# A change to a kernel

A Trainium2 kernel in Tile for eight cores. Each change is traced through the code before it is run; then its result is given, and at the end why.

## The inputs

From the reference program:

~~~python
D_MODEL = 1024
BATCH = 1
SEQ = 256
DEPTH = 2
CHUNK = 64
MEM_LEN = 256
D_MIX = D_MODEL
D_POOL = D_MIX // 4
D_SCONV = (D_MIX - D_POOL) // 2
D_CONF = D_MIX - D_POOL - D_SCONV
POOL_WINDOWS = (2, 4, 8, 16)
N_POOL_GROUPS = len(POOL_WINDOWS)
POOL_GROUP = D_POOL // N_POOL_GROUPS
SCONV_WIDTH = 3
CONF_WIDTH = 31
SPLITS = (D_POOL, D_POOL + D_SCONV, D_POOL + 2 * D_SCONV, D_POOL + 3 * D_SCONV,
          D_POOL + 3 * D_SCONV + D_CONF)
D_IN = D_POOL + 3 * D_SCONV + 2 * D_CONF
N_MEM_HEADS = 4
MEM_HEAD_DIM = D_MODEL // N_MEM_HEADS
D_FF = 2816
N_EXPERTS = 8
TOP_K = 2
D_FF_EXPERT = 3584
N_DENSE = (DEPTH + 1) // 2
N_MOE = DEPTH // 2
EPS = 1e-6
kernel_name = "hybrid_pool_sconv_conformer_moe_trunk"
_drawn_inputs = setup_float32
def setup_float32(seed: int = 0) -> dict:
    key = jax.random.key(0)
    ks = jax.random.split(key, 32)
    def nrm(k, shape, scale):
        return jax.random.normal(k, shape, dtype=jnp.float32) * scale
    def gain(k, shape):
        return 1.0 + 0.1 * jax.random.normal(k, shape, dtype=jnp.float32)
    L = DEPTH
    return {
        'x': nrm(ks[0], (BATCH, SEQ, D_MODEL), 1.0),
        'mem': nrm(ks[1], (BATCH, MEM_LEN, D_MODEL), 1.0),
        'mix_norm_g': gain(ks[2], (L, D_MODEL)),
        'w_in': nrm(ks[3], (L, D_MODEL, D_IN), D_MODEL ** -0.5),
        'pool_w': nrm(ks[4], (L, N_POOL_GROUPS, POOL_GROUP, POOL_GROUP), POOL_GROUP ** -0.5),
        'pool_scale': gain(ks[5], (L, D_POOL)),
        'sconv_w': nrm(ks[6], (L, SCONV_WIDTH, D_SCONV), SCONV_WIDTH ** -0.5),
        'conf_w': nrm(ks[7], (L, CONF_WIDTH, D_CONF), CONF_WIDTH ** -0.5),
        'conf_b': nrm(ks[8], (L, D_CONF), 0.02),
        'conf_ln_g': gain(ks[9], (L, D_CONF)),
        'conf_ln_b': nrm(ks[10], (L, D_CONF), 0.02),
        'group_norm_g': gain(ks[11], (L, D_MIX)),
        'w_out': nrm(ks[12], (L, D_MIX, D_MODEL), D_MIX ** -0.5),
        'mem_norm_g': gain(ks[13], (D_MODEL,)),
        'w_mem_kv': nrm(ks[14], (D_MODEL, 2 * D_MODEL), D_MODEL ** -0.5),
        'xattn_norm_g': gain(ks[15], (L, D_MODEL)),
        'w_q': nrm(ks[16], (L, D_MODEL, D_MODEL), D_MODEL ** -0.5),
        'w_o': nrm(ks[17], (L, D_MODEL, D_MODEL), D_MODEL ** -0.5),
        'ffn_norm_g': gain(ks[18], (L, D_MODEL)),
        'w_gu_dense': nrm(ks[19], (N_DENSE, D_MODEL, 2 * D_FF), D_MODEL ** -0.5),
        'w_down_dense': nrm(ks[20], (N_DENSE, D_FF, D_MODEL), D_FF ** -0.5),
        'w_router': nrm(ks[21], (N_MOE, D_MODEL, N_EXPERTS), D_MODEL ** -0.5),
        'w_gu_moe': nrm(ks[22], (N_MOE, N_EXPERTS, D_MODEL, 2 * D_FF_EXPERT), D_MODEL ** -0.5),
        'w_down_moe': nrm(ks[23], (N_MOE, N_EXPERTS, D_FF_EXPERT, D_MODEL), D_FF_EXPERT ** -0.5),
        'final_norm_g': gain(ks[24], (D_MODEL,)),
    }
def setup_float32(seed=0):
    import zlib
    import numpy as np
    out = dict(_drawn_inputs(seed))
    spreads = {}
    factors = {'xattn_norm_g': 2.779}
    for name, (base, spread) in spreads.items():
        noise = np.random.default_rng([zlib.crc32(name.encode()), seed]).standard_normal(out[name].shape)
        drawn = base * np.exp(spread * noise) if base else spread * noise
        out[name] = __import__('jax').numpy.asarray(drawn.astype(out[name].dtype))
    for name, factor in factors.items():
        out[name] = (out[name] * factor).astype(out[name].dtype)
    return out
def setup_inputs():
    return {k: jnp.asarray(v).astype(jnp.bfloat16) for k, v in setup_float32(0).items()}
~~~

## The kernel

This version passes the check below. Parts that the changes do not touch are left out, as marked.

~~~python
import contextlib
import numpy as np
import concourse.bass as bass
import concourse.tile as tile
from concourse import mybir
BF = mybir.dt.bfloat16
F32 = mybir.dt.float32
ACT = mybir.ActivationFunctionType
ALU = mybir.AluOpType
AX = mybir.AxisListType
G8 = [list(range(8))]
M8 = ("core_a", "core_b", "hbm")
EPS = 1e-6
D, T = 1024, 256
FF = 2816
FE = 3584
KB = 1024
WINDOW = 6
S_MAIN = 96
S_MORE = ((96, 128), (224, 32))
def input_shard_spec():
    return {
# ... lines 23 to 35 left out
NCB = 128 + 128 + 128 + 256 + 2
def _consts_bf():
    ident = np.eye(128, dtype=np.float32)
    tri = np.triu(np.ones((128, 128), np.float32), 1)
    ones = np.ones((128, 128), np.float32)
    iota = np.tile(np.arange(256, dtype=np.float32)[None, :], (128, 1))
    ind1 = np.zeros((128, 2), np.float32)
    ind1[64:96, 0] = 1.0
    ind1[0:48, 1] = 1.0
    return np.concatenate([ident, tri, ones, iota, ind1], axis=1)
def _pool_mats():
    m = np.zeros((4, 128, 2, 256), np.float32)
    for g, w in enumerate((2, 4, 8, 16)):
        a = np.zeros((256, 256), np.float32)
        for t in range(256):
            lo = max(0, t - w + 1)
            a[lo:t + 1, t] = 1.0 / min(t + 1, w)
            a[t, t] -= 1.0
        m[g] = a.reshape(2, 128, 256).transpose(1, 0, 2)
    return m
def kernel(tc, ins, outs):
    import ml_dtypes
# ... lines 58 to 61 left out
    ET = mybir.EngineType
    with tc.sbuf_pool(name="pp", bufs=1) as pp, tc.sbuf_pool(name="big", bufs=1) as big, \
            tc.psum_pool(name="ps", bufs=5) as psp, \
            tc.manual_schedule(engines={ET.PE, ET.Activation, ET.DVE}), contextlib.ExitStack() as stack:
        V, A, PE, P_ = nc.vector, nc.scalar, nc.tensor, nc.gpsimd
        tt, stt, ts = V.tensor_tensor, V.scalar_tensor_tensor, V.tensor_scalar
        act, mm = A.activation, PE.matmul
        def ps(shape, dt=F32, name="ps"):
            return psp.tile(shape, dt, name=name, tag="ps", bufs=5)
        def pl_(shape, dt=F32, name="pl"):
            return psp.tile(shape, dt, name=name, tag="lg", bufs=2)
        class Region:
            def __init__(self, base, size):
                self.base, self.size, self.cur = base, size, 0
            def reset(self, cur=0):
                self.cur = cur
            def __call__(self, shape, dt, name):
                n = int(np.prod(shape[1:])) * (4 if dt == F32 else 2)
                n = (n + 31) // 32 * 32
                assert self.cur + n <= self.size, (name, self.cur, n, self.size)
                t = big.tile(shape, dt, name=name, offset=self.base + self.cur)
                self.cur += n
                return t
        RA = Region(0, 80 * KB)
        RD = Region(112 * KB, 40 * KB)
        W = Region(152 * KB, 16 * KB)
        A.preload_act_table_set("natural_log_exp_and_others")
        CB = pp.tile([128, NCB], BF, name="CB")
        IDT = pp.tile([128, 128], BF, name="IDT")
        CF = pp.tile([128, 2], F32, name="CF")
        V.memset(CF[:, 0:1], EPS)
        V.memset(CF[:, 1:2], -float(np.log(16.0)))
        ident, tri, ones = IDT[:], CB[:, 128:256], CB[:, 256:384]
        iota, ind1 = CB[:, 384:640], CB[0:96, 640:642]
        epsc = CF[:, 0:1]
        wz = RA([128, 512], BF, "wz")
        V.memset(wz[:], 0.0)
        wmp = psp.tile([128, 512], F32, name="wmp", tag="wm", bufs=1)
        def warm(n, w=None):
            w = CB[:, 128:640] if w is None else w
            for _ in range(n):
                mm(wmp[:], w[:, 0:128], w, start=True, stop=True)
        bulk = []
        def wrow(dst, src):
            i = nc.sync.dma_start(dst, src)
            if len(bulk) >= WINDOW + 8:
                tc.add_manual_dep(i.ins, bulk[-WINDOW].ins.name,
                                  mybir.DependencyInfo(mybir.DependencyClass.Sync, mybir.DependencyReason.DATA),
                                  reason="bounds the bytes queued ahead of an exchange")
            bulk.append(i)
        xt = RA([128, 2, D], BF, "xt")
        for n in range(2):
            wrow(xt[:, n, :], ins["x"][0, n * 128:(n + 1) * 128, :])
        xn = RA([128, 2, D], BF, "xn")
        VR = RA([64, 128], BF, "VR")
        VA = RA([8, 128], BF, "VA")
        CW = RA([62, 384], BF, "CW")
        CFB = [R([1, 384], BF, f"CFB{l}") for l, R in ((0, RA), (1, RD))]
        A.dma_start(IDT[:], cstb[:, 0:128])
        A.dma_start(CW[:], ins["conf_w"][:, :, :].rearrange("l k c -> (l k) c"))
        V.memset(VR[:], 0.0)
        hpad = RA([128, 8, 288], BF, "hpad")
        V.memset(hpad[:, :, 0:32], 0.0)
        xalls = [pp.tile([128, 8, 288], BF, name=f"xall{i}") for i in range(2)]
        for t in xalls:
            V.memset(t[:, :, 0:32], 0.0)
        rx0 = pp.tile([128, 8, 256], BF, name="rx0")
        rx1 = pp.tile([128, 8, 256], BF, name="rx1")
        S8s = [pp.tile([128, 8, 2], F32, name=f"S8{i}") for i in range(2)]
        S16 = pp.tile([128, 8, 4], F32, name="S16")
        yc_all = pp.tile([128, 8, 96], BF, name="yc_all")
        cc = stack.enter_context(tc.collective(
            replica_groups=G8, sems=22,
            shared_outs=[xalls[0][:, :, 32:288], xalls[1][:, :, 32:288], rx0[:], rx1[:], S8s[0][:], S8s[1][:], S16[:], yc_all[:]]))
        sems = list(cc.sems)
        rbp = pp.tile([128, 288], F32, name="rbp")
        V.memset(rbp[:, 0:32], 0.0)
        P_.dma_start(VA[:], ins["mix_norm_g"][0:1, :].rearrange("l (k p) -> (l k) p", p=128))
        P_.dma_start(CB[:, 128:NCB], cstb[:, 128:NCB])
        rows = {}
        nrow = [0]
        def vrow(key, ap, n, c0=0, w=128, eng=None, at=None):
            r = nrow[0] if at is None else at
            (eng or P_).dma_start(VR[r:r + n, c0:c0 + w], ap)
            if at is None:
                rows[key] = r
                nrow[0] += n
        vrow("memg", ins["mem_norm_g"][:].rearrange("(k p) -> k p", p=128), 8)
        vrow("lng", ins["conf_ln_g"][:, :].rearrange("l (k p) -> (l k) p", p=128), 6)
        vrow("lnb", ins["conf_ln_b"][:, :].rearrange("l (k p) -> (l k) p", p=128), 6)
        for l in range(2):
            P_.dma_start(CFB[l][:], ins["conf_b"][l:l + 1, :])
        vrow("xag", ins["xattn_norm_g"][:, :], 2)
        vrow("ffg", ins["ffn_norm_g"][:, :], 2)
        vrow("fing", ins["final_norm_g"][:].rearrange("(o p) -> o p", o=1), 1)
        vrow("scw", ins["sconv_w"][:, :, :].rearrange("l k c -> (l k) c"), 6, 0, 48)
        vrow("psc", ins["pool_scale"][:, :], 2, 64, 32)
# ... lines 159 to 162 left out
        def load_wc(l, R):
            w = ins["w_in"][l, :, :].rearrange("(k p) c -> p k c", p=128)
            Wc[l] = []
            for k2 in range(4):
                t = R([128, 2, 768], BF, f"wc{l}{k2}")
                if l == 0:
                    wrow(t[:], w[:, 2 * k2:2 * k2 + 2, 1408:2176])
                else:
                    for i in range(2):
                        wrow(t[:, i, :], w[:, 2 * k2 + i, 1408:2176])
                Wc[l].append(t)
        def load_wab(l, R):
            w = ins["w_in"][l, :, :].rearrange("(k p) c -> p k c", p=128)
            Wab[l] = R([128, 8, 144], BF, f"wab{l}")
            for i, base in enumerate((256, 640, 1024)):
                wrow(Wab[l][:, :, 48 * i:48 * i + 48], w[:, :, bass.ds(sp_pid * 48 + base, 48)])
            Wp[l] = R([128, 8, 64], BF, f"wp{l}")
            wrow(Wp[l][:], w[:, :, bass.ds((sp_pid // 2) * 64, 64)])
            PW[l] = R([64, 32], BF, f"pw{l}")
            wrow(PW[l][:], ins["pool_w"][l, 0, :, :])
        def load_out(l, R):
            wo = ins["w_out"][l, :, :]
            Woc[l] = R([128, 3, 128], BF, f"woc{l}")
            wrow(Woc[l][:], wo[640:1024, :].rearrange("(k p) c -> p k c", p=128))
            Woab[l] = R([96, 8, 128], BF, f"woab{l}")
            wrow(Woab[l][0:48, :, :], wo[256:640, :].rearrange("(r p) c -> p r c", p=48))
            wrow(Woab[l][64:96, :, :], wo[0:256, :].rearrange("(r p) c -> p r c", p=32))
        def load_attn(l, R):
            Wq[l] = R([128, 8, 256], BF, f"wq{l}")
            for k in range(0, 8, 2):
                wrow(Wq[l][:, k:k + 2, :], ins["w_q"][l, k * 128:(k + 2) * 128, :].rearrange("(k p) c -> p k c", p=128))
            Wo[l] = R([128, 8, 128], BF, f"wo{l}")
            for k in range(0, 8, 4):
                wrow(Wo[l][:, k:k + 4, :], ins["w_o"][l, k * 128:(k + 4) * 128, :].rearrange("(k p) c -> p k c", p=128))
        load_wc(0, RA)
        sp_pid = nc.sync.partition_id()
        dv_pid = V.partition_id()
        dv_half = V.snap(dv_pid % 2)
        pe_pid = PE.partition_id()
        pe_half = PE.snap((pe_pid % 2) * 128)
        pe_win = PE.snap(pe_pid * 32 + 2)
        load_wab(0, RA)
        xres0 = RA([128, 2, 128], BF, "xres0")
        vrow("mixg1", ins["mix_norm_g"][1:2, bass.ds(sp_pid * 128, 128)], 1, eng=nc.sync)
        vrow("gnab", ins["group_norm_g"][:, bass.ds(sp_pid * 48 + 256, 48)], 2, 0, 48, eng=nc.sync)
        vrow(None, ins["group_norm_g"][:, bass.ds(sp_pid * 32, 32)], 2, 64, 32, eng=nc.sync, at=rows["gnab"])
        wrow(xres0[:], ins["x"][0, :, bass.ds(sp_pid * 128, 128)].rearrange("(n p) d -> p n d", p=128))
        PM = RD([128, 2, 256], BF, "PM")
# ... lines 211 to 236 left out
        wrt = pp.tile([128, 8, 9], BF, name="wrt")
# ... lines 238 to 242 left out
        GW, DW = {}, {}
        SLOT = {0: 5, 1: 6, 2: 0, 3: 1, 4: 2, 5: 3, 6: 4}
        def load_gu(j):
            t = big.tile([128, 2, 8, 512], BF, name=f"gw{j}", offset=SLOT[j] * 16 * KB)
            for b in range(2):
                for k in range(8):
                    wrow(t[:, b, k, :], wgu[:, k, b * FE + j * 512:b * FE + (j + 1) * 512])
            GW[j] = t
        def load_dn(j):
            t = big.tile([128, 4, D], BF, name=f"dw{j}", offset=(112 + 8 * j) * KB)
            for i in range(4):
                for h in range(2):
                    wrow(t[:, i, h * 512:(h + 1) * 512], wdn[:, 4 * j + i, h * 512:(h + 1) * 512])
            DW[j] = t
        load_gu(0)
        load_gu(1)
        def rsqrt(dst, src, n):
            act(dst, src, ACT.Ln, bias=epsc[0:src.shape[0], :], scale=1.0 / n)
            act(dst, dst, ACT.Exp, scale=-0.5)
        def sigmoid_of(dst, src):
            act(dst, src, ACT.Exp, scale=-1.0)
            act(dst, dst, ACT.Ln, bias=1.0)
            act(dst, dst, ACT.Exp, scale=-1.0)
        def send(dst, src, pat, a2a=False):
            sem = sems.pop(0)
            inc = cc.remote_dma_broadcast_einops(dst, src, remote_sem=sem, **{"rearrange" if a2a else "repeat": pat})
            return sem, inc, dst
        def recv(*tokens):
            for sem, inc, dst in tokens:
                cc.wait_inc(sem, inc, acquire=[dst])
        def rms_stats(src, o):
            ss = pp.tile([128, 2], F32, name="ss", bufs=2)
            act(o[:, 0, :], src[:, 0, :], ACT.Square, accum_out=ss[:, 0:1])
            stt(o[:, 1, :], src[:, 1, :], 1.0, src[:, 1, :], ALU.mult, ALU.mult, accum_out=ss[:, 1:2])
            rr = pp.tile([128, 2], F32, name="rr", bufs=2)
            rsqrt(rr[:], ss[:], D)
            return rr
        def transpose_gain(src, dst_fn, gfn, k2):
            p = ps([128, 2, 256], BF)
            for kk in range(2):
                for n in range(2):
                    k = 2 * k2 + kk
                    PE.transpose(p[:, kk, n * 128:(n + 1) * 128], src[:, n, k * 128:(k + 1) * 128], ident)
            ts(dst_fn(2 * k2), p[:, 0, :], gfn(2 * k2), None, ALU.mult)
            act(dst_fn(2 * k2 + 1), p[:, 1, :], ACT.Copy, scale=gfn(2 * k2 + 1))
        VT = pp.tile([128, 64], F32, name="VT")
        def vec(key, i=0, n=1):
            return VT[:, rows[key] + i:rows[key] + i + n]
        warm(6, wz[:])
        rr0 = rms_stats(xt, xn)
        g0 = pp.tile([128, 8], F32, name="g0")
        p0 = ps([128, 8], BF)
        PE.transpose(p0[:], VA[:], ident[0:8, 0:8])
        V.tensor_copy(g0[:], p0[:])
        cw = RD([128, 3, 62], BF, "cw")
        pc = ps([128, 3, 64], BF)
        for ct in range(3):
            PE.transpose(pc[:, ct, 0:62], CW[:, ct * 128:(ct + 1) * 128], ident[0:62, 0:62])
        V.tensor_copy(cw[:], pc[:, :, 0:62])
        warm(4, wz[:])
        for n in range(2):
            ts(xn[:, n, :], xt[:, n, :], rr0[:, n:n + 1], None, ALU.mult)
        for k2 in range(4):
            transpose_gain(xn, lambda k: hpad[:, k, 32:288], lambda k: g0[:, k:k + 1], k2)
# ... lines 307 to 310 left out
        xres = pp.tile([128, T], F32, name="xres")
        xgp = pp.tile([128, T], F32, name="xgp")
        def late_small():
            p = ps([128, 64], BF)
            PE.transpose(p[:], VR[:], ident[0:64, 0:64])
            V.tensor_copy(VT[:], p[:])
            p = ps([128, 256], BF)
            for n in range(2):
                PE.transpose(p[:, n * 128:(n + 1) * 128], xres0[:, n, :], ident)
            V.tensor_copy(xres[:], p[:])
        KT = RD([128, 2, 256], BF, "KT")
        Vm = RD([128, 2, 256], BF, "Vm")
        def mem_pieces():
            mn = big.tile([128, 2, D], BF, name="mn", offset=0)
            mT = big.tile([128, 8, 256], BF, name="mT", offset=4 * KB)
            rm = [None]
            def stats():
                rm[0] = rms_stats(memt, mn)
            def scale():
                for n in range(2):
                    ts(mn[:, n, :], memt[:, n, :], rm[0][:, n:n + 1], None, ALU.mult)
            def tr(k2):
                transpose_gain(mn, lambda k: mT[:, k, :], lambda k: vec("memg", k), k2)
            def kv(j):
                p = ps([128, 256])
                for k in range(8):
                    mm(p[:], wkv[:, k, j * 128:(j + 1) * 128], mT[:, k, :], start=(k == 0), stop=(k == 7))
                V.tensor_copy(KT[:, j, :], p[:])
                p = ps([128, 256])
                for k in range(8):
                    mm(p[:], mT[:, k, j * 128:(j + 1) * 128], wkv[:, k, 256:512], start=(k == 0), stop=(k == 7))
                A.copy(Vm[:, j, :], p[:])
            return stats, scale, tr, kv
        nx = [0]
        def prep_x(gv):
            ts(xgp[:], xres[:], gv, None, ALU.mult)
        def send_x(dp, gv, wn=5):
            xall, S8 = xalls[nx[0] % 2], S8s[nx[0] % 2]
            nx[0] += 1
            xg = pp.tile([128, T], BF, name="xg", tag="xg")
            stt(xg[:], dp, gv, xgp[:], ALU.mult, ALU.add)
            tx = send(xall[:, :, 32:288], xg[:], "R p f -> S p R f")
            tt(xres[:], xres[:], dp, ALU.add)
            sq = pp.tile([128, T], BF, name="sq", tag="sq")
            act(sq[:], xres[:], ACT.Square)
            p = ps([128, 2])
            for n in range(2):
                mm(p[:, n:n + 1], sq[:, n * 128:(n + 1) * 128], ones[:, 0:1], start=True, stop=True)
            s1 = pp.tile([128, 2], F32, name="s1")
            V.tensor_copy(s1[:], p[:])
            recv(tx, send(S8[:], s1[:], "R p f -> S p R f"))
            warm(wn)
            return xall, S8
        def s_sum(S8):
            ss = pp.tile([128, 2], F32, name="ssum2", bufs=2)
            V.tensor_reduce(ss[:], S8[:].rearrange("p r n -> p n r"), AX.X, ALU.add)
            return ss
        def row_bcast(p, cols):
            dgs = pp.tile([128, len(cols), 128], BF, name=f"dgs{len(cols)}")
            for i, c in enumerate(cols):
                ts(dgs[:, i, :], ident, c, None, ALU.mult)
            mm(p, ones, dgs[:].rearrange("p a b -> p (a b)"), start=True, stop=True)
        def r_bcast(ss, dst):
            p = ps([128, 256])
            row_bcast(p[:], [ss[:, 0:1], ss[:, 1:2]])
            rsqrt(dst, p[:], D)
        def mixer(l, h, S8, gnext, mem=None):
            wc, wab, wp, pw = Wc[l], Wab[l], Wp[l], PW[l]
            b3 = lambda a: a.unsqueeze(2).broadcast_to([128, 3, 32])
            zg = ps([128, 3, 64])
            za = ps([128, 3, 64])
            for z, base in ((zg, 384), (za, 0)):
                for ct in range(3):
                    for k in range(8):
                        mm(z[:, ct, 0:62], wc[k // 2][:, k % 2, base + ct * 128:base + (ct + 1) * 128],
                           h[:, k, bass.ds(pe_win, 62)], start=(k == 0), stop=(k == 7))
            sg = W([128, 3, 62], F32, "sg")
            hc = W([128, 3, 62], BF, "hc")
            if l:
                ss = s_sum(S8)
                r_bcast(ss, rbp[:, 32:288])
                rt = pp.tile([128, 2], F32, name="rt", bufs=2)
                rsqrt(rt[:], ss[:], D)
                rwv = rbp[:, bass.ds(dv_pid * 32 + 2, 62)]
                rw = W([128, 62], F32, "rw")
                V.tensor_copy(rw[:], rwv)
                rwb = rw[:].unsqueeze(1).broadcast_to([128, 3, 62])
                tt(sg[:], zg[:, :, 0:62], rwb, ALU.mult)
                ts(sg[:], sg[:], -44.0, None, ALU.max)
                sigmoid_of(sg[:], sg[:])
                zar = W([128, 3, 62], F32, "zar")
                tt(zar[:], za[:, :, 0:62], rwb, ALU.mult)
            else:
                ts(sg[:], zg[:, :, 0:62], -44.0, None, ALU.max)
                sigmoid_of(sg[:], sg[:])
            up = ps([128, 2, 64])
# ... lines 407 to 410 left out
            if l == 0:
                A.copy(ut[:], up[:])
                tt(hc[:], za[:, :, 0:62], sg[:], ALU.mult)
            else:
                for n in range(2):
                    act(ut[:, n, :], up[:, n, :], ACT.Copy, scale=rt[:, n:n + 1])
                tt(hc[:], zar[:], sg[:], ALU.mult)
            zs = {}
            def zsm(i):
                zs[i] = ps([48, 256], name=f"zs{i}")
                for k in range(8):
                    mm(zs[i][:], wab[:, k, 48 * i:48 * i + 48], h[:, k, 32:288], start=(k == 0), stop=(k == 7))
# ... lines 423 to 435 left out
            if l == 0:
                A.copy(gc[:], zs[2][:])
                late_small()
            else:
                tt(gc[:], zs[2][:], rb48, ALU.mult)
                tt(gc[:], gc[:], rb48, ALU.mult)
            plb = W([64, 256], BF, "plb")
            A.copy(plb[:], pl[:])
            ya = ps([96, 256])
            mm(ya[64:96, :], pw[:], plb[:], start=True, stop=True)
            yraw = W([96, 256], F32, "yraw")
            P_.memset(yraw[32:64, :], 0.0)
            act(yraw[64:96, :], ya[64:96, :], ACT.Copy, scale=vec("psc", l)[64:96, :])
            vv = W([48, 258], F32, "vv")
            P_.memset(vv[:, 0:2], 0.0)
            tt(vv[:, 2:258], gc[:], zs[0][:], ALU.mult)
            w3 = [vec("scw", 3 * l + i)[0:48, :] for i in range(3)]
            ts(gc[:], vv[:, 0:256], w3[0], None, ALU.mult)
            stt(gc[:], vv[:, 1:257], w3[1], gc[:], ALU.mult, ALU.add)
            stt(gc[:], vv[:, 2:258], w3[2], gc[:], ALU.mult, ALU.add)
            cp = pl_([128, 3, 32], name="cp")
            for ct in range(3):
                mm(cp[:, ct, :], CFB[l][0:1, ct * 128:(ct + 1) * 128], ones[0:1, 0:32], start=(ct == 0), stop=False, skip_group_check=True)
            for k in range(31):
                mm(cp[:], ident, prod[:, k, :, :], start=False, stop=(k == 30), skip_group_check=True)
            tt(yraw[0:48, :], gc[:], zs[1][:], ALU.mult)
            if l:
                tt(yraw[0:48, :], yraw[0:48, :], rb48, ALU.mult)
            yab = W([96, 256], BF, "yab")
            ts(yab[:], yraw[:], vec("gnab", l)[0:96, :], None, ALU.mult)
            tab = send(rx0[0:96, :, :], yab[:], "R p f -> S p R f")
            cpb = W([128, 3, 32], BF, "cpb")
            act(cpb[:], cp[:], ACT.Copy, scale=-1.0 / 384)
            for i in range(3):
                for ct in range(3):
                    mm(cp[:, i, :], ones, cpb[:, ct, :], start=False, stop=(ct == 2), skip_group_check=True)
            ysq = W([96, 256], BF, "ysq")
            act(ysq[:], yraw[:], ACT.Square)
            cq = W([128, 3, 32], BF, "cq")
            act(cq[:], cp[:], ACT.Square)
            p = ps([128, 2, 2])
            for n in range(2):
                mm(p[:, n, :], ysq[:, n * 128:(n + 1) * 128], ind1, start=True, stop=True)
            s2 = W([128, 2, 2], F32, "s2")
            for i, m in enumerate((256, 384)):
                ts(s2[:, i, :], p[:, :, i], 1.0 / m, None, ALU.mult)
            tS = send(S16[:], s2[:].rearrange("p a b -> p (a b)"), "R p f -> S p R f")
            vp = pl_([128, 2, 3, 32], name="vp")
# ... lines 484 to 518 left out
            rab = pp.tile([128, 2, 256], F32, name="rab", tag="me")
# ... lines 520 to 538 left out
        def attention(l, xall, S8, gnext):
# ... lines 540 to 558 left out
            E = W([128, 256], BF, "E")
            ssum = W([128, 1], F32, "ssum")
            act(E[:], sp_[:], ACT.Exp, bias=nb[:], scale=rsc[:], accum_out=ssum[:])
            warm(2)
            ri = W([128, 1], F32, "ri")
            V.reciprocal(ri[:], ssum[:])
            dgr = W([128, 128], BF, "dgr")
            ts(dgr[:], ident, ri[:], None, ALU.mult)
            pt = ps([128, 2, 128])
            pT = W([128, 2, 128], BF, "pT")
            for j in range(2):
                mm(pt[:, j, :], E[:, j * 128:(j + 1) * 128], dgr[:], start=True, stop=True)
            V.tensor_copy(pT[:, 0, :], pt[:, 0, :])
            A.copy(pT[:, 1, :], pt[:, 1, :])
            op = ps([128, 2, 128])
            for j in range(2):
# ... lines 575 to 577 left out
            V.tensor_copy(oT[:, 0, :], op[:, 0, :])
            A.copy(oT[:, 1, :], op[:, 1, :])
            to = send(rx1[:], oT[:].rearrange("p a b -> p (a b)"), "R p f -> S p R f")
            prep_x(gnext)
            warm(6)
            recv(to)
            ov = rx1[:].rearrange("p (h n) (j t) -> p h n j t", n=2, j=2)
            dp = pl_([128, 256], name="dp")
            for hd in range(4):
                for j in range(2):
                    mm(dp[:].rearrange("p (n t) -> p n t", n=2), Wo[l][:, 2 * hd + j, :], ov[:, hd, :, j, :],
                       start=(hd == 0 and j == 0), stop=(hd == 3 and j == 1))
            return dp
        def reduce_scatter(trs, gnext, n=6):
            prep_x(gnext)
            warm(n)
            recv(trs)
            dp = pl_([128, 256], name="dp")
            for r in range(8):
                mm(dp[:], ident, rx0[:, r, :], start=(r == 0), stop=(r == 7))
            return dp
        def ffn_dense(xall, S8, gnext):
            rb = rbp[:, 32:288]
# ... lines 601 to 603 left out
            PJ = (128, 128, 96)
            def half(b):
                z = [ps([128, 2, 256]), ps([128, 256])]
                z = [z[0][:, 0, :], z[0][:, 1, :], z[1][:]]
                for j in range(3):
                    for k in range(8):
                        mm(z[j][0:PJ[j], :], wgd[:, k, b * 352 + j * 128:b * 352 + j * 128 + PJ[j]], xall[:, k, 32:288], start=(k == 0), stop=(k == 7))
                    if b == 0 and j == 0:
                        r_bcast(s_sum(S8), rb)
                    yield j, PJ[j], z[j]
            for j, M, z in half(0):
                tt(g[0:M, j, :], z[0:M, :], rb[0:M, :], ALU.mult)
                ts(g[0:M, j, :], g[0:M, j, :], -44.0, None, ALU.max)
                sigmoid_of(e[0:M, j, :], g[0:M, j, :])
                tt(g[0:M, j, :], g[0:M, j, :], rb[0:M, :], ALU.mult)
            for j, M, z in half(1):
                tt(g[0:M, j, :], g[0:M, j, :], e[0:M, j, :], ALU.mult)
                tt(actT[0:M, j, :], z[0:M, :], g[0:M, j, :], ALU.mult)
            pt8 = W([128, 8, 256], BF, "pt8")
            warm(4)
            for m in range(8):
                p = ps([128, 256])
                for j in range(3):
                    M = 128 if j < 2 else 96
                    mm(p[:], wdd[0:M, j, m * 128:(m + 1) * 128], actT[0:M, j, :], start=(j == 0), stop=(j == 2))
                if m % 2:
                    A.copy(pt8[:, m, :], p[:])
                else:
                    V.tensor_copy(pt8[:, m, :], p[:])
            return reduce_scatter(send(rx0[:], pt8[:], "R p S f -> S p R f", a2a=True), gnext)
        def moe(xall, S8):
            lp = ps([128, 2, 16])
            for n in range(2):
                for k in range(8):
                    mm(lp[:, n, 0:9], xall[:, k, 32 + n * 128:160 + n * 128], wrt[:, k, :], start=(k == 0), stop=(k == 7))
            tps = []
            for n in range(2):
                p = ps([128, 1024], BF)
                for k in range(8):
                    PE.transpose(p[:, k * 128:(k + 1) * 128], xall[:, k, 32 + n * 128:160 + n * 128], ident)
                tps.append(p)
            rt = pp.tile([128, 2], F32, name="rt", bufs=2)
            rsqrt(rt[:], s_sum(S8)[:], D)
            lg = pp.tile([128, 2, 9], F32, name="lg")
            m8 = pp.tile([128, 2, 8], F32, name="m8")
            msk = W([128, 2], BF, "msk")
            mskf = pp.tile([128, 2], F32, name="mskf")
            for n in range(2):
                ts(lg[:, n, :], lp[:, n, 0:9], rt[:, n:n + 1], None, ALU.mult)
                V.max(m8[:, n, :], lg[:, n, 0:8])
            tt(msk[:], lg[:, :, 8], m8[:, :, 1], ALU.is_ge)
            xtok = W([128, 2, D], BF, "xtok")
            for n in range(2):
                act(xtok[:, n, 512:], tps[n][:, 512:], ACT.Copy, scale=rt[:, n:n + 1])
            pp_ = ps([128, 4])
            mm(pp_[:, 0:1], tri, msk[:, 0:1], start=True, stop=True)
            mm(pp_[:, 1:2], tri, msk[:, 1:2], start=True, stop=False)
            mm(pp_[:, 1:2], ones, msk[:, 0:1], start=False, stop=True)
            tt(mskf[:], lg[:, :, 8], m8[:, :, 1], ALU.is_ge)
            ts(xtok[:, 0, 0:512], tps[0][:, 0:512], rt[:, 0:1], None, ALU.mult)
            pos = pp.tile([128, 2], F32, name="pos")
            V.tensor_copy(pos[:], pp_[:, 0:2])
            cnt = pp.tile([1, 1], mybir.dt.int32, name="cnt")
            S = S_MAIN
            P = pp.tile([128, 2, 128], BF, name="P", tag="P")
            Pg = pp.tile([128, 2, 128], BF, name="Pg", tag="sq")
            for n in range(2):
                ts(P[:, n, 0:S], iota[:, 0:S], pos[:, n:n + 1], mskf[:, n:n + 1], ALU.is_equal, ALU.mult)
            ts(xtok[:, 1, 0:512], tps[1][:, 0:512], rt[:, 1:2], None, ALU.mult)
            load_dn(5)
            load_dn(6)
            hg = pp.tile([128, 8, 128], BF, name="hg", tag="hg")
            for k4 in range(2):
                p = ps([128, 4, S])
                for kk in range(4):
                    k = 4 * k4 + kk
                    for n in range(2):
                        mm(p[:, kk, :], xtok[:, n, k * 128:(k + 1) * 128], P[:, n, 0:S], start=(n == 0), stop=(n == 1))
                if k4:
                    A.copy(hg[:, 4 * k4:4 * k4 + 4, 0:S], p[:])
                else:
                    V.tensor_copy(hg[:, 4 * k4:4 * k4 + 4, 0:S], p[:])
            cp_ = ps([1, 1])
            for n in range(2):
                mm(cp_[:], ones[:, 0:1], msk[:, n:n + 1], start=(n == 0), stop=(n == 1))
            V.tensor_copy(cnt[:], cp_[:])
            ee = pp.tile([128, 2, 2], F32, name="ee")
            tt(ee[:, :, 0], m8[:, :, 1], m8[:, :, 0], ALU.subtract)
            tt(ee[:, :, 1], lg[:, :, 8], m8[:, :, 0], ALU.subtract)
            act(ee[:], ee[:], ACT.Exp)
            gate = pp.tile([128, 2], F32, name="gate")
            ts(gate[:], ee[:, :, 0], 1.0, None, ALU.add)
            V.reciprocal(gate[:], gate[:])
            tt(gate[:], gate[:], mskf[:], ALU.mult)
            tt(gate[:], gate[:], ee[:, :, 1], ALU.mult)
            for n in range(2):
                ts(Pg[:, n, 0:S], iota[:, 0:S], pos[:, n:n + 1], gate[:, n:n + 1], ALU.is_equal, ALU.mult)
            PgT = pp.tile([128, 2, 128], BF, name="PgT", tag="xg")
            acts = [pp.tile([128, 4, 96], BF, name=f"act{j}") for j in range(7)]
            pt8 = rx1
            def gate_up(hgt, S, mid=None):
                for j in range(7):
                    gp = ps([128, 4, S])
                    up = ps([128, 4, S])
                    for b, z in ((0, gp), (1, up)):
                        for i4 in range(4):
                            for k in range(8):
                                mm(z[:, i4, :], GW[j][:, b, k, i4 * 128:(i4 + 1) * 128], hgt[:, k, 0:S], start=(k == 0), stop=(k == 7))
                    g = pp.tile([128, 4, 96], BF, name="mg")
                    ts(g[:, :, 0:S], gp[:], -44.0, None, ALU.max)
                    e = pp.tile([128, 4, 128], F32, name="me", tag="me")
                    sigmoid_of(e[:, :, 0:S], g[:, :, 0:S])
                    tt(g[:, :, 0:S], up[:], g[:, :, 0:S], ALU.mult)
                    tt(acts[j][:, :, 0:S], g[:, :, 0:S], e[:, :, 0:S], ALU.mult)
                    if j == 1 and mid:
                        mid()
            def gate_T(S):
                pgt = ps([128, 2, 128], BF)
                for n in range(2):
                    PE.transpose(pgt[0:S, n, :], Pg[:, n, 0:S], ident)
                A.copy(PgT[0:S, :, :], pgt[0:S, :, :])
            def combine(y, S, add):
                for m in range(8):
                    p = ps([128, 256])
                    mm(p[:], y[0:S, m * 128:(m + 1) * 128], PgT[0:S, :, :].rearrange("s n t -> s (n t)"), start=True, stop=True)
                    if add:
                        tt(pt8[:, m, :], pt8[:, m, :], p[:], ALU.add)
                    elif m % 2:
                        A.copy(pt8[:, m, :], p[:])
                    else:
                        V.tensor_copy(pt8[:, m, :], p[:])
            gate_up(hg, S, lambda: gate_T(S))
            yT = pp.tile([128, 8, 128], BF, name="yT", tag="hg")
            y = pp.tile([128, D], BF, name="y", tag="y")
            yp = [pl_([128, 4, S], name=f"yp{h}") for h in range(2)]
            for f in range(28):
                for m in range(8):
                    mm(yp[m // 4][:, m % 4, :], DW[f // 4][:, f % 4, m * 128:(m + 1) * 128], acts[f // 4][:, f % 4, 0:S], start=(f == 0 and m % 4 == 0), stop=(f == 27), skip_group_check=True)
            n_tok = nc.values_load(cnt[0:1, 0:1], engines=(ET.PE, ET.Activation, ET.DVE), min_val=0, max_val=256)
            V.tensor_copy(yT[:, 0:4, 0:S], yp[0][:])
            A.copy(yT[:, 4:8, 0:S], yp[1][:])
            yq = ps([128, D], BF)
            for m in range(8):
                PE.transpose(yq[0:S, m * 128:(m + 1) * 128], yT[:, m, 0:S], ident)
            V.tensor_copy(y[0:S, 0:512], yq[0:S, 0:512])
            A.copy(y[0:S, 512:], yq[0:S, 512:])
            combine(y, S, False)
            def more():
                buf = yc_all[:].rearrange("p a b -> p (a b)")
                xk = buf[:, 0:256].rearrange("p (n d) -> p n d", n=2)
                aT = buf[:, 256:768].rearrange("p (i s) -> p i s", i=4)
                for s0, w in S_MORE:
                    for n in range(2):
                        ts(P[:, n, 0:w], iota[:, s0:s0 + w], pos[:, n:n + 1], mskf[:, n:n + 1], ALU.is_equal, ALU.mult)
                        ts(Pg[:, n, 0:w], iota[:, s0:s0 + w], pos[:, n:n + 1], gate[:, n:n + 1], ALU.is_equal, ALU.mult)
                    gate_T(w)
                    for k in range(8):
                        p = ps([128, 2, 128], BF)
                        for n in range(2):
                            PE.transpose(p[:, n, :], xall[:, k, 32 + n * 128:160 + n * 128], ident)
                        for n in range(2):
                            ts(xk[:, n, :], p[:, n, :], rt[:, n:n + 1], None, ALU.mult)
                        p = ps([128, 128])
                        for n in range(2):
                            mm(p[:, 0:w], xk[:, n, :], P[:, n, 0:w], start=(n == 0), stop=(n == 1))
                        V.tensor_copy(yT[:, k, 0:w], p[:, 0:w])
                    yp = [pl_([128, 512], name=f"yp{h}") for h in range(2)]
                    for j in range(7):
                        z = [ps([128, 512]) for _ in range(2)]
                        for b in range(2):
                            for k in range(8):
                                mm(z[b][0:w, :], yT[:, k, 0:w], GW[j][:, b, k, :], start=(k == 0), stop=(k == 7))
                        g = y[0:w, 0:512]
                        ts(g, z[0][0:w, :], -44.0, None, ALU.max)
                        e = pp.tile([128, 512], F32, name="me", tag="me")
                        sigmoid_of(e[0:w, :], g)
                        tt(g, z[1][0:w, :], g, ALU.mult)
                        tt(g, g, e[0:w, :], ALU.mult)
                        p = ps([128, 4, 128], BF)
                        for i in range(4):
                            PE.transpose(p[:, i, 0:w], y[0:w, i * 128:(i + 1) * 128], ident[0:w, 0:w])
                        V.tensor_copy(aT[:, :, 0:w], p[:, :, 0:w])
                        for i in range(4):
                            for h in range(2):
                                mm(yp[h][0:w, :], aT[:, i, 0:w], DW[j][:, i, h * 512:(h + 1) * 512],
                                   start=(j == 0 and i == 0), stop=(j == 6 and i == 3))
                    for h in range(2):
                        V.tensor_copy(y[0:w, h * 512:(h + 1) * 512], yp[h][0:w, :])
                    combine(y, w, True)
            with tc.If(n_tok > S, preferred_fallthrough_block=False):
                more()
            return send(rx0[:], pt8[:], "R p S f -> S p R f", a2a=True)
        mem = mem_pieces()
        dp = mixer(0, hpad, None, vec("xag", 0), mem)
        xall, S8 = send_x(dp[:], vec("xag", 0), 0)
        mem[3](1)
        for j in (2, 3, 4):
            load_gu(j)
        W.reset()
        dp = attention(0, xall, S8, vec("ffg", 0))
        xall, S8 = send_x(dp[:], vec("ffg", 0))
        load_gu(5)
        W.reset()
        dp = ffn_dense(xall, S8, vec("mixg1"))
        load_gu(6)
        xall, S8 = send_x(dp[:], vec("mixg1"))
        W.reset()
        dp = mixer(1, xall, S8, vec("xag", 1))
        xall, S8 = send_x(dp[:], vec("xag", 1))
        W.reset()
        dp = attention(1, xall, S8, vec("ffg", 1))
        for j in range(5):
            load_dn(j)
        xall, S8 = send_x(dp[:], vec("ffg", 1))
        W.reset()
        dp = reduce_scatter(moe(xall, S8), vec("fing"), 2)
        xall, S8 = send_x(dp[:], vec("fing"), 4)
        tps = []
        for n in range(2):
            p = ps([128, 1024], BF)
            for k in range(8):
                PE.transpose(p[:, k * 128:(k + 1) * 128], xall[:, k, 32 + n * 128:160 + n * 128], ident)
            tps.append(p)
        rt = pp.tile([128, 2], F32, name="rt", bufs=2)
        rsqrt(rt[:], s_sum(S8)[:], D)
        for n in range(2):
            ot = pp.tile([128, 1024], BF, name=f"ot{n}", tag=("y", "hg")[n])
            act(ot[:, 512:], tps[n][:, 512:], ACT.Copy, scale=rt[:, n:n + 1])
            ts(ot[:, 0:512], tps[n][:, 0:512], rt[:, n:n + 1], None, ALU.mult)
            nc.sync.dma_start(out[0, n * 128:(n + 1) * 128, :], ot[:])
~~~

## The check

Each version is built for the chip and then run in the instruction-level simulator with its race detector on. The run must end, and the outputs must be finite and agree with the reference within bounds. A version can fail by a data race, a semaphore race, a deadlock, NaN or inf, wrong values, a read of memory that it has not written, or a refusal by the build. The simulator fills memory that was never written with NaN and refuses most reads of bytes that still belong to an earlier tile. Tile gives a tile its slot at its first write; tiles of one tag take their slots in the order in which the code first writes them, while other ready work may be reordered; a deadlock over slots is found when the kernel is built.

## Change 1, to the kernel above

~~~diff
--- before.py
+++ after.py
@@ -131,7 +131,7 @@
         S16 = pp.tile([128, 8, 4], F32, name="S16")
         yc_all = pp.tile([128, 8, 96], BF, name="yc_all")
         cc = stack.enter_context(tc.collective(
-            replica_groups=G8, sems=22,
+            replica_groups=G8, sems=25,
             shared_outs=[xalls[0][:, :, 32:288], xalls[1][:, :, 32:288], rx0[:], rx1[:], S8s[0][:], S8s[1][:], S16[:], yc_all[:]]))
         sems = list(cc.sems)
         rbp = pp.tile([128, 288], F32, name="rbp")
@@ -366,10 +366,10 @@
             V.tensor_reduce(ss[:], S8[:].rearrange("p r n -> p n r"), AX.X, ALU.add)
             return ss
         def row_bcast(p, cols):
-            dgs = pp.tile([128, len(cols), 128], BF, name=f"dgs{len(cols)}")
+            dgs = pp.tile([128, 4, 128], BF, name="dgs")[:, 0:len(cols), :]
             for i, c in enumerate(cols):
                 ts(dgs[:, i, :], ident, c, None, ALU.mult)
-            mm(p, ones, dgs[:].rearrange("p a b -> p (a b)"), start=True, stop=True)
+            mm(p, ones, dgs.rearrange("p a b -> p (a b)"), start=True, stop=True)
         def r_bcast(ss, dst):
             p = ps([128, 256])
             row_bcast(p[:], [ss[:, 0:1], ss[:, 1:2]])
@@ -666,7 +666,7 @@
             cnt = pp.tile([1, 1], mybir.dt.int32, name="cnt")
             S = S_MAIN
             P = pp.tile([128, 2, 128], BF, name="P", tag="P")
-            Pg = pp.tile([128, 2, 128], BF, name="Pg", tag="sq")
+            Pg = pp.tile([128, 4, 128], BF, name="Pg", tag="dgs")
             for n in range(2):
                 ts(P[:, n, 0:S], iota[:, 0:S], pos[:, n:n + 1], mskf[:, n:n + 1], ALU.is_equal, ALU.mult)
             ts(xtok[:, 1, 0:512], tps[1][:, 0:512], rt[:, 1:2], None, ALU.mult)
@@ -683,10 +683,15 @@
                     A.copy(hg[:, 4 * k4:4 * k4 + 4, 0:S], p[:])
                 else:
                     V.tensor_copy(hg[:, 4 * k4:4 * k4 + 4, 0:S], p[:])
-            cp_ = ps([1, 1])
-            for n in range(2):
-                mm(cp_[:], ones[:, 0:1], msk[:, n:n + 1], start=(n == 0), stop=(n == 1))
-            V.tensor_copy(cnt[:], cp_[:])
+            msk8 = pp.tile([128, 2, 8], BF, name="msk8")
+            for n in range(2):
+                ts(msk8[:, n, :], lg[:, n, 0:8], m8[:, n, 1:2], None, ALU.is_ge)
+            cp_ = ps([1, 8])
+            for n in range(2):
+                mm(cp_[:], ones[:, 0:1], msk8[:, n, :], start=(n == 0), stop=(n == 1))
+            cmx = pp.tile([1, 1], F32, name="cmx")
+            V.tensor_reduce(cmx[:], cp_[:], AX.X, ALU.max)
+            V.tensor_copy(cnt[:], cmx[:])
             ee = pp.tile([128, 2, 2], F32, name="ee")
             tt(ee[:, :, 0], m8[:, :, 1], m8[:, :, 0], ALU.subtract)
             tt(ee[:, :, 1], lg[:, :, 8], m8[:, :, 0], ALU.subtract)
@@ -698,7 +703,7 @@
             tt(gate[:], gate[:], ee[:, :, 1], ALU.mult)
             for n in range(2):
                 ts(Pg[:, n, 0:S], iota[:, 0:S], pos[:, n:n + 1], gate[:, n:n + 1], ALU.is_equal, ALU.mult)
-            PgT = pp.tile([128, 2, 128], BF, name="PgT", tag="xg")
+            PgT = pp.tile([128, 2, 128], BF, name="PgT")
             acts = [pp.tile([128, 4, 96], BF, name=f"act{j}") for j in range(7)]
             pt8 = rx1
             def gate_up(hgt, S, mid=None):
@@ -739,15 +744,16 @@
             for f in range(28):
                 for m in range(8):
                     mm(yp[m // 4][:, m % 4, :], DW[f // 4][:, f % 4, m * 128:(m + 1) * 128], acts[f // 4][:, f % 4, 0:S], start=(f == 0 and m % 4 == 0), stop=(f == 27), skip_group_check=True)
-            n_tok = nc.values_load(cnt[0:1, 0:1], engines=(ET.PE, ET.Activation, ET.DVE), min_val=0, max_val=256)
+            n_tok = nc.values_load(cnt[0:1, 0:1], min_val=0, max_val=256)
             V.tensor_copy(yT[:, 0:4, 0:S], yp[0][:])
             A.copy(yT[:, 4:8, 0:S], yp[1][:])
-            yq = ps([128, D], BF)
-            for m in range(8):
-                PE.transpose(yq[0:S, m * 128:(m + 1) * 128], yT[:, m, 0:S], ident)
-            V.tensor_copy(y[0:S, 0:512], yq[0:S, 0:512])
-            A.copy(y[0:S, 512:], yq[0:S, 512:])
-            combine(y, S, False)
+            def main():
+                yq = ps([128, D], BF)
+                for m in range(8):
+                    PE.transpose(yq[0:S, m * 128:(m + 1) * 128], yT[:, m, 0:S], ident)
+                V.tensor_copy(y[0:S, 0:512], yq[0:S, 0:512])
+                A.copy(y[0:S, 512:], yq[0:S, 512:])
+                combine(y, S, False)
             def more():
                 buf = yc_all[:].rearrange("p a b -> p (a b)")
                 xk = buf[:, 0:256].rearrange("p (n d) -> p n d", n=2)
@@ -790,9 +796,31 @@
                     for h in range(2):
                         V.tensor_copy(y[0:w, h * 512:(h + 1) * 512], yp[h][0:w, :])
                     combine(y, w, True)
-            with tc.If(n_tok > S, preferred_fallthrough_block=False):
+            with tc.If(n_tok <= S, preferred_fallthrough_block=True) as fits:
+                main()
+                finish(pt8)
+            nx[0] -= 1
+            with fits.Else():
+                main()
                 more()
-            return send(rx0[:], pt8[:], "R p S f -> S p R f", a2a=True)
+                finish(pt8)
+        def finish(pt8):
+            gv = vec("fing")
+            dp = reduce_scatter(send(rx0[:], pt8[:], "R p S f -> S p R f", a2a=True), gv)
+            xall, S8 = send_x(dp[:], gv, 4)
+            tps = []
+            for n in range(2):
+                p = ps([128, 1024], BF)
+                for k in range(8):
+                    PE.transpose(p[:, k * 128:(k + 1) * 128], xall[:, k, 32 + n * 128:160 + n * 128], ident)
+                tps.append(p)
+            rt = pp.tile([128, 2], F32, name="rt", bufs=2)
+            rsqrt(rt[:], s_sum(S8)[:], D)
+            for n in range(2):
+                ot = rx1[:, 4 * n:4 * n + 4, :].rearrange("p a b -> p (a b)")
+                act(ot[:, 512:], tps[n][:, 512:], ACT.Copy, scale=rt[:, n:n + 1])
+                ts(ot[:, 0:512], tps[n][:, 0:512], rt[:, n:n + 1], None, ALU.mult)
+                nc.sync.dma_start(out[0, n * 128:(n + 1) * 128, :], ot)
         mem = mem_pieces()
         dp = mixer(0, hpad, None, vec("xag", 0), mem)
         xall, S8 = send_x(dp[:], vec("xag", 0), 0)
@@ -816,18 +844,4 @@
             load_dn(j)
         xall, S8 = send_x(dp[:], vec("ffg", 1))
         W.reset()
-        dp = reduce_scatter(moe(xall, S8), vec("fing"), 2)
-        xall, S8 = send_x(dp[:], vec("fing"), 4)
-        tps = []
-        for n in range(2):
-            p = ps([128, 1024], BF)
-            for k in range(8):
-                PE.transpose(p[:, k * 128:(k + 1) * 128], xall[:, k, 32 + n * 128:160 + n * 128], ident)
-            tps.append(p)
-        rt = pp.tile([128, 2], F32, name="rt", bufs=2)
-        rsqrt(rt[:], s_sum(S8)[:], D)
-        for n in range(2):
-            ot = pp.tile([128, 1024], BF, name=f"ot{n}", tag=("y", "hg")[n])
-            act(ot[:, 512:], tps[n][:, 512:], ACT.Copy, scale=rt[:, n:n + 1])
-            ts(ot[:, 0:512], tps[n][:, 0:512], rt[:, n:n + 1], None, ALU.mult)
-            nc.sync.dma_start(out[0, n * 128:(n + 1) * 128, :], ot[:])
+        moe(xall, S8)
~~~

### Trace

1. The hunks in order.
   - `sems=22` becomes `sems=25`: the pool that `send` pops.
   - `row_bcast`: the tile is now `[128, 4, 128]`, named `dgs`, sliced to `len(cols)`. It replaces one name per length.
   - `Pg` grows to `[128, 4, 128]` and moves from tag `sq` to tag `dgs`.
   - The count: `msk8`, `cp_` `[1, 8]`, a max into `cmx`, then `cnt`.
   - `PgT` leaves tag `xg` and takes its own slot.
   - `values_load` loses its engine list. `main()` wraps transpose, `y` and `combine`.
   - `If(n_tok <= S)` and `Else` each trace `main` and `finish`; `Else` also traces `more`. `nx[0] -= 1` stands between them.
   - `finish` holds the old tail, with `ot` now inside `rx1`, and `warm` 6 instead of 2.
   - The tail in the main flow is removed.

2. Semaphores. `send_x` is called six times at two sends each: 12. Each mixer sends `yab`, `s2` and, by the shared output `yc_all`, one more in left-out lines: 6. Attention gives 2, `ffn_dense` 1, `moe` 1. The sum is 22, the old constant. `finish` holds 1 + 2 = 3 sends and is traced twice, so 3 more pops: 25. The list empties exactly, and no semaphore serves both branches.

3. Can cores take different branches? Then a core would wait on its If-semaphores while peers increment the Else ones. The old count came from the core's own column, `msk`. The new one compares `lg[:, n, 0:8]` with `m8[:, n, 1:2]`, for all eight experts. `lg` comes from `xall`, filled by `"R p f -> S p R f"`, hence the same bytes on each core, and from `s_sum(S8)`, likewise broadcast. The contents of `wrt` are partly left out, but `V.max(m8[:, n, :], lg[:, n, 0:8])` already needs columns 0 to 7 to be all experts, with column 8 the own one. Column order there cannot alter a maximum. Every core therefore gets the same `cnt` and the same branch.

4. Operands of the count. `ts` reads fp32 SBUF with an fp32 `[128,1]` scalar and writes bf16 0/1. `mm` with `ones[:, 0:1]` and `[128, 8]` gives `[1, 8]`, 32 bytes in one bank, accumulated in fp32 over n = 0, 1. `tensor_reduce` takes PSUM `[1, 8]` to SBUF `[1, 1]`; the Trainium skill's PSUM page permits VectorE to read any dtype there. `tensor_copy` then makes an int32, at most 256 as `max_val` says. `msk8` and `cmx` are fully written before reading.

5. A core with few tokens in `Else`: with `pos` below 96, `iota[:, 96:224]` never equals it for a selected token, so `P` and `Pg` are zeros. `yT` is 0, the sigmoid is finite, `y` is 0, and `combine(..., True)` adds 0. The widths 96 + 128 + 32 = 256 cover every position. Values hold in both branches.

6. Tags shared across branches: does a tile first written in the If need the slot of one that Else still needs?
   - `xg` and `sq` are allocated by `send_x` inside the If. `PgT` and `Pg` used to live there and are read by `main` and `more` in Else. Both have moved.
   - `ot` used tags `y` and `hg`; `y` and `yT` are needed in Else. `ot` now lives in `rx1`.
   - `rt`, `bufs=2`: `moe` holds one slot, and each arm's `finish` takes the other. The last reads of `moe`'s `rt` are in `more()`, emitted before Else's `finish` writes its own.
   - `lg`: the outer `yp` pair is copied to `yT` before the If. Afterwards one `dp` in the If, and `yp` pairs then `dp` in Else.
   - `me` and `P` are not touched by `finish`.
   No evicted tile is read.

7. The single `dgs` slot. `row_bcast` emits its `ts` writes and then at once the `mm` that reads them, so the next call's first write waits on an already emitted matmul. `Pg` is first written in `moe`, which calls no `row_bcast`, and `finish` calls none either. The slice `[:, 0:2, :]` is contiguous for "p (a b)", giving 256 columns; four entries give 512, one bank. No slot cycle appears.

8. Space. Removed: a separate `dgs2` of 512 bytes, if a four-column call exists in the left-out mixer lines, as the 4 and the `[128, 2, 256]` `rab` suggest. Added: `PgT` 512, `msk8` 32, `cmx` 32. `Pg` costs nothing extra in a 1024-byte slot. Net growth is about 64 bytes. The printed `pp` tiles come to about 40,480 bytes against 40,960 (208 KiB less 168 KiB of `big`), with hidden small tiles uncounted. The total cannot be completed, and the growth is small.

9. `ot` over `rx1`. `pt8 = rx1` is the source of the send into `rx0`; `act(ot[:, 512:], ...)` overwrites it later. Is that send's read ordered first? The source is a tracked tile access, just as `xg` is rewritten by successive `send_x` calls. In addition, the core's `recv(trs)` and two later exchanges come before it. The last remote writes to `rx1` came in `attention(1)`, acquired by `recv(to)`. The two halves `4 * n:4 * n + 4` are disjoint, 1024 columns each, and are written fully before their store.

10. `nx`. The `xall` that `moe` reads came from the fifth `send_x` (nx 4, buffer 0). In the If, nx 5 picks buffer 1. The decrement makes Else pick buffer 1 too, so `more()` reading `xalls[0]` is not overwritten. `xres` gets its `tt` in one executed branch only. `nx[0] -= 1` emits no instruction, so Else still follows its If directly.

11. Engines. The stores on `nc.sync` and whichever engine issues the sends now sit in a branch, so they need `n_tok`; dropping `engines=` makes the load cover them. `load_dn(5)` and `load_dn(6)` are issued before the If, and their waits are on `xtok` and other W tiles, whose readers precede the load too. `y` is first written inside each branch by `main`, rows 0 to 95, before `combine` reads those rows; `more` writes `y[0:w]` before its own reads. `finish` is defined before `moe` is called.

12. Weighing. The semaphore count, the uniform branch, the slot moves and the buffers all close. The remaining risk is remote exchanges inside a conditional and the narrow space. The riskiest new access is `ot` written over the send source `rx1`; `recv(trs)` with tracking of the send's read closes it. The forecast is a pass.

Verdict before the run: it passes the check (chance of passing: 72 in 100).

### Result

The version passed the check.

## Why change 1 passed

A near version deadlocked:

~~~text
concourse.bass_interp.DeadlockException: Deadlock detected!
Tile dp_2472 (needed by I-2473, InstMatmult from kernel.py::597) is waiting for a slot of tag 'lg' of pool 'ps' (bufs=2); all of that tag's slots are held by yp0_2185, yp1_2186.
If the tiles on a line above must be live at the same time, raise bufs= for their tag or give some of them another tag.
Core 0, ins I-2474, InstMatmult from kernel.py::597 deadlocked waiting for instruction I-2473, InstMatmult from kernel.py::597 to start in instruction I-2474
Core 0, ins I-2475, InstMatmult from kernel.py::597 deadlocked waiting for instruction I-2474, InstMatmult from kernel.py::597 to start in instruction I-2475
[cut]
~~~

From that version to this one:

~~~diff
--- before.py
+++ after.py
@@ -367,8 +367,8 @@
             return ss
         def row_bcast(p, cols):
-            dgs = pp.tile([128, len(cols), 128], BF, name=f"dgs{len(cols)}")
+            dgs = pp.tile([128, 4, 128], BF, name="dgs")[:, 0:len(cols), :]
             for i, c in enumerate(cols):
                 ts(dgs[:, i, :], ident, c, None, ALU.mult)
-            mm(p, ones, dgs[:].rearrange("p a b -> p (a b)"), start=True, stop=True)
+            mm(p, ones, dgs.rearrange("p a b -> p (a b)"), start=True, stop=True)
         def r_bcast(ss, dst):
             p = ps([128, 256])
@@ -667,5 +667,5 @@
             S = S_MAIN
             P = pp.tile([128, 2, 128], BF, name="P", tag="P")
-            Pg = pp.tile([128, 2, 128], BF, name="Pg", tag="sq")
+            Pg = pp.tile([128, 4, 128], BF, name="Pg", tag="dgs")
             for n in range(2):
                 ts(P[:, n, 0:S], iota[:, 0:S], pos[:, n:n + 1], mskf[:, n:n + 1], ALU.is_equal, ALU.mult)
@@ -704,5 +704,5 @@
             for n in range(2):
                 ts(Pg[:, n, 0:S], iota[:, 0:S], pos[:, n:n + 1], gate[:, n:n + 1], ALU.is_equal, ALU.mult)
-            PgT = pp.tile([128, 2, 128], BF, name="PgT", tag="xg")
+            PgT = pp.tile([128, 2, 128], BF, name="PgT")
             acts = [pp.tile([128, 4, 96], BF, name=f"act{j}") for j in range(7)]
             pt8 = rx1
@@ -746,7 +746,7 @@
                     mm(yp[m // 4][:, m % 4, :], DW[f // 4][:, f % 4, m * 128:(m + 1) * 128], acts[f // 4][:, f % 4, 0:S], start=(f == 0 and m % 4 == 0), stop=(f == 27), skip_group_check=True)
             n_tok = nc.values_load(cnt[0:1, 0:1], min_val=0, max_val=256)
+            V.tensor_copy(yT[:, 0:4, 0:S], yp[0][:])
+            A.copy(yT[:, 4:8, 0:S], yp[1][:])
             def main():
-                V.tensor_copy(yT[:, 0:4, 0:S], yp[0][:])
-                A.copy(yT[:, 4:8, 0:S], yp[1][:])
                 yq = ps([128, D], BF)
                 for m in range(8):
~~~

The change could most easily have broken over slots that a tile still needed by `Else` shares with a tile first written in the If arm. The near version shows it with tag `lg` (`bufs=2`). There the copies `V.tensor_copy(yT[:, 0:4, 0:S], yp[0][:])` and `A.copy(yT[:, 4:8, 0:S], yp[1][:])` stood inside `main()`, which is traced once per arm. The `Else` copy therefore still read `yp0_2185` and `yp1_2186` after the If arm's `finish` wanted a `dp`. The message says so: `dp_2472` waits for a slot of `lg`, both held by those two tiles. The matmul needing `dp` precedes, in the code, the `Else` read of them.

In this version both copies stand before `with tc.If(n_tok <= S, ...)`, so the `yp` pair has its last reader before either arm, and `dp` gets a slot. The message names the tiles that hold the slots; Tile frees a slot only after the last access to its tile.

`Pg` leaving `sq` and `PgT` leaving `xg` remove the same pattern: `gate_T` and `combine` in `Else` read them, while `send_x` in the If arm first writes new `xg` and `sq` tiles. That those two tags alone would also deadlock is likely, not run.

On a chip. No chip run of this version is shown, and a pass in the simulator leaves that open.

The trace in hindsight. The forecast was right. Step 6 decided it: "The outer `yp` pair is copied to `yT` before the If", together with the moves out of `xg` and `sq`.

Step 11 holds where the lines are printed: `main` writes rows 0 to 95 of `y` before `combine` reads `y[0:S, ...]`, and `DW[5]` at (112 + 8 * 5) KB = 152 KB lies over `msk` and `xtok`, whose readers precede the load. Which earlier W tiles lie under `DW[6]` at 160 KB rests on left-out lines.

Step 12 gives `recv(trs)` too much credit for the overwrite of `rx1`. It makes later accesses of `rx0` wait for the pieces that arrive there, and says nothing of this core's own reads of `rx1`; the tracking of the send's read carries that point.

Step 2's 22 (12 + 6 + 2 + 1 + 1) rests on the left-out mixer send. Step 8's 40,480 is the exact sum of the printed `pp` tiles of the changed version, each padded to 32 bytes and each shared tag counted once; only the left-out tiles are missing from it. The pass settles the space doubt, at the build, and the sends inside the arm that was taken, in the simulator.

To carry over. When code is moved into both arms of an If/Else, check for each slot tag that an arm allocates from whether an earlier tile of that tag is still read in either arm.
